# RoPE kernel reworked to 64-row units: tables built on chip, PSUM staging of x, and a new split of work across the engines

A Trainium2 kernel in Tile, reviewed for correctness before it was run.

## The reference

~~~python
import numpy as np
def setup_inputs():
    batch, n_heads, seq, head_dim = (8, 8, 1024, 64)
    freqs = 1.0 / 10000 ** (2 * np.arange(head_dim // 2) / head_dim)
    positions = np.arange(seq)
    angles = np.outer(positions, freqs)
    return {'x': np.random.randn(batch, n_heads, seq, head_dim).astype(np.float32), 'cos_cached': np.cos(angles).astype(np.float32), 'sin_cached': np.sin(angles).astype(np.float32)}
def reference(x: np.ndarray, cos_cached: np.ndarray, sin_cached: np.ndarray) -> np.ndarray:
    half = x.shape[-1] // 2
    x_first, x_second = (x[:, :, :, :half].copy(), x[:, :, :, half:].copy())
    out_first = x_first * cos_cached - x_second * sin_cached
    out_second = x_first * sin_cached + x_second * cos_cached
    return np.concatenate([out_first, out_second], axis=-1).astype(np.float32)
import numpy as _np_drawn
_drawn = setup_inputs
def setup_inputs():
    _np_drawn.random.seed(101391557)
    return _drawn()
~~~

## The kernel before

This version passed the check below.

~~~python
from contextlib import ExitStack
import concourse.bass as bass
import concourse.tile as tile
from concourse import mybir
from concourse._compat import with_exitstack
@with_exitstack
def kernel_body(
    ctx: ExitStack,
    tc: tile.TileContext,
    x: bass.AP,
    cos_cached: bass.AP,
    sin_cached: bass.AP,
    out: bass.AP,
):
    nc = tc.nc
    fp32 = mybir.dt.float32
    TT = mybir.AluOpType
    P = nc.NUM_PARTITIONS
    b, h, seq, hd = x.shape
    half = hd // 2
    R = 32
    F = R * hd
    T = R * half
    Q = seq // R
    reps = P // Q
    n_ch = (b * h * seq) // (R * P)
    G = 512 // half
    assert seq % R == 0 and P % Q == 0 and Q % 32 == 0
    xf = x.rearrange("b h s d -> (b h s d)").rearrange(
        "(c p m) -> c p m", p=P, m=F)
    of = out.rearrange("b h s d -> (b h s d)").rearrange(
        "(c p m) -> c p m", p=P, m=F)
    ctx.enter_context(tc.manual_schedule())
    const = ctx.enter_context(tc.tile_pool(name="const", bufs=1))
    xp = ctx.enter_context(tc.tile_pool(name="xp", bufs=1))
    tv = ctx.enter_context(tc.tile_pool(name="tv", bufs=6))
    tg = ctx.enter_context(tc.tile_pool(name="tg", bufs=1))
    pt = ctx.enter_context(
        tc.tile_pool(name="pt", bufs=1, space=bass.MemoryType.PSUM))
    pa = ctx.enter_context(
        tc.tile_pool(name="pa", bufs=1, space=bass.MemoryType.PSUM))
    cs = const.tile([P, T], fp32, name="cs")
    sn = const.tile([P, T], fp32, name="sn")
    plus = const.tile([P, P], fp32, name="plus")
    minus = const.tile([P, P], fp32, name="minus")
    csp = pt.tile([P, T], fp32, name="csp")
    snp = pt.tile([P, T], fp32, name="snp")
    acc = pa.tile([P, F], fp32, name="acc")
    nc.sync.dma_start(out=sn[0:Q], in_=sin_cached.rearrange("(p n) j -> p (n j)", p=Q))
    nc.scalar.dma_start(out=cs[0:Q], in_=cos_cached.rearrange("(p n) j -> p (n j)", p=Q))
    xt = []
    for first, n in [(0, 1), (1, 1)] + [(c, 2) for c in range(2, n_ch, 2)]:
        t = xp.tile([P, n, F], fp32, name=f"x{first}")
        nc.sync.dma_start(out=t, in_=xf[first:first + n].rearrange("c p m -> p c m"))
        xt += [t[:, i] for i in range(n)]
    nc.gpsimd.memset(plus, 0.0)
    nc.gpsimd.affine_select(out=plus, in_=plus, compare_op=TT.not_equal, fill=1.0,
                            base=0, pattern=[[-1, P]], channel_multiplier=1)
    nc.scalar.mul(minus, plus, -1.0)
    for r in range(reps):
        nc.vector.tensor_copy(out=snp[r * Q:(r + 1) * Q], in_=sn[0:Q])
        nc.scalar.copy(out=csp[r * Q:(r + 1) * Q], in_=cs[0:Q])
    for t in (sn, cs):
        for r in range(1, reps):
            nc.gpsimd.tensor_copy(out=t[r * Q:(r + 1) * Q], in_=t[0:Q])
    def rows(t, n0=0, n1=R):
        return t[:, n0 * hd:n1 * hd].rearrange("p (n k j) -> p n k j", k=2, j=half)
    def tab(t, n0=0, n1=R):
        v = t[:, n0 * half:n1 * half].rearrange("p (n o j) -> p n o j", o=1, j=half)
        return v.to_broadcast([P, n1 - n0, 2, half])
    def products(eng, c, s, ctab, stab):
        xr = rows(xt[c])
        eng.tensor_tensor(out=rows(s), in0=xr, in1=tab(stab), op=TT.mult)
        eng.tensor_tensor(out=xr, in0=xr, in1=tab(ctab), op=TT.mult)
    def sums(eng, c, s, n0, n1):
        xr, sr = rows(xt[c], n0, n1), rows(s, n0, n1)
        eng.tensor_tensor(out=xr[:, :, 0], in0=xr[:, :, 0], in1=sr[:, :, 1], op=TT.subtract)
        eng.tensor_tensor(out=xr[:, :, 1], in0=xr[:, :, 1], in1=sr[:, :, 0], op=TT.add)
    def store(q, c, n0=0, n1=R):
        q.dma_start(out=of[c][:, n0 * hd:n1 * hd], in_=xt[c][:, n0 * hd:n1 * hd])
    def on_pool(c):
        s = tg.tile([P, F], fp32, name="gs")
        products(nc.gpsimd, c, s, cs, sn)
        sums(nc.gpsimd, c, s, 0, R)
        store(nc.sync, c)
    def vector_pool(c, cuts=(0, R)):
        s = tv.tile([P, F], fp32, name="vs")
        products(nc.vector, c, s, csp, snp)
        for n0, n1 in zip(cuts, cuts[1:]):
            sums(nc.gpsimd, c, s, n0, n1)
            store(nc.sync, c, n0, n1)
    def vector_tensor(c):
        s = tv.tile([P, F], fp32, name="vs")
        products(nc.vector, c, s, csp, snp)
        for n0 in range(0, R, G):
            xr, sr = rows(xt[c], n0, n0 + G), rows(s, n0, n0 + G)
            a = acc[:, n0 * hd:(n0 + G) * hd].rearrange("p (k n j) -> p k n j", k=2, j=half)
            for k in range(2):
                nc.tensor.matmul(a[:, k], plus, xr[:, :, k], start=True, stop=False)
                nc.tensor.matmul(a[:, k], plus if k else minus, sr[:, :, 1 - k],
                                 start=False, stop=True)
            nc.scalar.copy(out=xr, in_=a.rearrange("p k n j -> p n k j"))
        store(nc.scalar, c)
    def vector_alone(c):
        products(nc.vector, c, acc, csp, snp)
        sums(nc.vector, c, acc, 0, R)
        store(nc.scalar, c)
    vector_tensor(0)
    on_pool(1)
    vector_pool(2)
    vector_pool(3)
    vector_tensor(4)
    on_pool(6)
    vector_pool(5)
    vector_tensor(7)
    vector_pool(8)
    vector_tensor(9)
    vector_pool(10)
    vector_tensor(11)
    vector_pool(12)
    vector_pool(13)
    vector_pool(14, (0, G, R))
    vector_alone(15)
_INS = ['x', 'cos_cached', 'sin_cached']
_OUTS = [((8, 8, 1024, 64), 'float32')]
def kernel(**inputs):
    import numpy as _np
    import concourse.bacc as _bacc
    import concourse.tile as _tile
    from concourse import mybir as _mybir
    from concourse.bass_utils import run_bass_kernel_spmd as _run
    nc = _bacc.Bacc("TRN2", target_bir_lowering=False, num_devices=1)
    arrays, args = {}, []
    for name in _INS:
        a = _np.ascontiguousarray(inputs[name])
        if a.dtype.kind in "iu":
            a = a.astype(_np.int64)
        arrays[f"in_{name}_dram"] = a
        args.append(nc.dram_tensor(f"in_{name}_dram", a.shape, _mybir.dt.from_np(a.dtype), kind="ExternalInput").ap())
    for i, (shape, dtype) in enumerate(_OUTS):
        dt = _mybir.dt.from_np(_np.dtype(dtype))
        args.append(nc.dram_tensor(f"out_{i}_dram", shape, dt, kind="ExternalOutput").ap())
    with _tile.TileContext(nc) as tc:
        kernel_body(tc, *args)
    r = _run(nc, [arrays], core_ids=[0])
    got = tuple(r.results[0][f"out_{i}_dram"] for i in range(len(_OUTS)))
    return got[0]
~~~

## The change

The kernel now gives each partition 64 consecutive rows, so the input becomes eight 2 MiB units. Each cos/sin table is loaded once onto 32 partitions and spread on chip: a selection matmul makes the even half, a stream shuffle plus quadrant copies the odd half. ScalarE stages x into PSUM in 24-row chunks so that VectorE reads one operand from PSUM and one from SBUF. The sums are divided among GpSimd, TensorE (identity and minus-identity accumulation) and VectorE by a fixed schedule, and the start-up PSUM pools are closed and reopened as two staging buffers and one accumulator.

~~~diff
--- before.py
+++ after.py
@@ -17,111 +17,166 @@
     TT = mybir.AluOpType
     P = nc.NUM_PARTITIONS
     b, h, seq, hd = x.shape
     half = hd // 2
-    R = 32
+    R = 64
     F = R * hd
     T = R * half
-    Q = seq // R
-    reps = P // Q
-    n_ch = (b * h * seq) // (R * P)
-    G = 512 // half
-    assert seq % R == 0 and P % Q == 0 and Q % 32 == 0
+    n_u = (b * h * seq) // (R * P)
+    BK = 512
+    G = BK // half
+    Q = 32
+    H = R // 2
+    C = H * half
+    assert seq == Q * H and n_u == 8 and R == 4 * G and H == 2 * G
     xf = x.rearrange("b h s d -> (b h s d)").rearrange(
-        "(c p m) -> c p m", p=P, m=F)
+        "(u p m) -> u p m", p=P, m=F)
     of = out.rearrange("b h s d -> (b h s d)").rearrange(
-        "(c p m) -> c p m", p=P, m=F)
+        "(u p m) -> u p m", p=P, m=F)
     ctx.enter_context(tc.manual_schedule())
     const = ctx.enter_context(tc.tile_pool(name="const", bufs=1))
     xp = ctx.enter_context(tc.tile_pool(name="xp", bufs=1))
-    tv = ctx.enter_context(tc.tile_pool(name="tv", bufs=6))
+    tv = ctx.enter_context(tc.tile_pool(name="tv", bufs=3))
     tg = ctx.enter_context(tc.tile_pool(name="tg", bufs=1))
-    pt = ctx.enter_context(
-        tc.tile_pool(name="pt", bufs=1, space=bass.MemoryType.PSUM))
-    pa = ctx.enter_context(
-        tc.tile_pool(name="pa", bufs=1, space=bass.MemoryType.PSUM))
     cs = const.tile([P, T], fp32, name="cs")
     sn = const.tile([P, T], fp32, name="sn")
+    sel = const.tile([Q, P], fp32, name="sel")
     plus = const.tile([P, P], fp32, name="plus")
     minus = const.tile([P, P], fp32, name="minus")
-    csp = pt.tile([P, T], fp32, name="csp")
-    snp = pt.tile([P, T], fp32, name="snp")
-    acc = pa.tile([P, F], fp32, name="acc")
-    nc.sync.dma_start(out=sn[0:Q], in_=sin_cached.rearrange("(p n) j -> p (n j)", p=Q))
-    nc.scalar.dma_start(out=cs[0:Q], in_=cos_cached.rearrange("(p n) j -> p (n j)", p=Q))
-    xt = []
-    for first, n in [(0, 1), (1, 1)] + [(c, 2) for c in range(2, n_ch, 2)]:
-        t = xp.tile([P, n, F], fp32, name=f"x{first}")
-        nc.sync.dma_start(out=t, in_=xf[first:first + n].rearrange("c p m -> p c m"))
-        xt += [t[:, i] for i in range(n)]
+    raw = tv.tile([P, F], fp32, name="raw", tag="s")
+    rs, rc = raw[0:Q, 0:C], raw[0:Q, C:2 * C]
+    nc.sync.dma_start(out=rs, in_=sin_cached.rearrange("(q n) j -> q (n j)", q=Q))
+    nc.scalar.dma_start(out=rc, in_=cos_cached.rearrange("(q n) j -> q (n j)", q=Q))
+    xt = [xp.tile([P, F], fp32, name=f"x{u}") for u in range(n_u)]
+    for m0, m1 in ((0, F // 2), (F // 2, F)):
+        nc.sync.dma_start(out=xt[0][:, m0:m1], in_=xf[0][:, m0:m1])
+    for u in range(1, n_u):
+        nc.sync.dma_start(out=xt[u], in_=xf[u])
+    nc.gpsimd.memset(sel, 0.0)
+    s3 = sel.rearrange("q (r j) -> q r j", j=Q // 2)
+    nc.gpsimd.affine_select(out=s3, in_=s3, compare_op=TT.not_equal, fill=1.0,
+                            base=0, pattern=[[0, 2 * P // Q], [-2, Q // 2]],
+                            channel_multiplier=1)
     nc.gpsimd.memset(plus, 0.0)
     nc.gpsimd.affine_select(out=plus, in_=plus, compare_op=TT.not_equal, fill=1.0,
                             base=0, pattern=[[-1, P]], channel_multiplier=1)
     nc.scalar.mul(minus, plus, -1.0)
-    for r in range(reps):
-        nc.vector.tensor_copy(out=snp[r * Q:(r + 1) * Q], in_=sn[0:Q])
-        nc.scalar.copy(out=csp[r * Q:(r + 1) * Q], in_=cs[0:Q])
-    for t in (sn, cs):
-        for r in range(1, reps):
-            nc.gpsimd.tensor_copy(out=t[r * Q:(r + 1) * Q], in_=t[0:Q])
-    def rows(t, n0=0, n1=R):
+    def rows(t, n0, n1):
         return t[:, n0 * hd:n1 * hd].rearrange("p (n k j) -> p n k j", k=2, j=half)
-    def tab(t, n0=0, n1=R):
+    def tab(t, n0, n1):
         v = t[:, n0 * half:n1 * half].rearrange("p (n o j) -> p n o j", o=1, j=half)
         return v.to_broadcast([P, n1 - n0, 2, half])
-    def products(eng, c, s, ctab, stab):
-        xr = rows(xt[c])
-        eng.tensor_tensor(out=rows(s), in0=xr, in1=tab(stab), op=TT.mult)
-        eng.tensor_tensor(out=xr, in0=xr, in1=tab(ctab), op=TT.mult)
-    def sums(eng, c, s, n0, n1):
-        xr, sr = rows(xt[c], n0, n1), rows(s, n0, n1)
-        eng.tensor_tensor(out=xr[:, :, 0], in0=xr[:, :, 0], in1=sr[:, :, 1], op=TT.subtract)
-        eng.tensor_tensor(out=xr[:, :, 1], in0=xr[:, :, 1], in1=sr[:, :, 0], op=TT.add)
-    def store(q, c, n0=0, n1=R):
-        q.dma_start(out=of[c][:, n0 * hd:n1 * hd], in_=xt[c][:, n0 * hd:n1 * hd])
-    def on_pool(c):
-        s = tg.tile([P, F], fp32, name="gs")
-        products(nc.gpsimd, c, s, cs, sn)
-        sums(nc.gpsimd, c, s, 0, R)
-        store(nc.sync, c)
-    def vector_pool(c, cuts=(0, R)):
-        s = tv.tile([P, F], fp32, name="vs")
-        products(nc.vector, c, s, csp, snp)
-        for n0, n1 in zip(cuts, cuts[1:]):
-            sums(nc.gpsimd, c, s, n0, n1)
-            store(nc.sync, c, n0, n1)
-    def vector_tensor(c):
-        s = tv.tile([P, F], fp32, name="vs")
-        products(nc.vector, c, s, csp, snp)
-        for n0 in range(0, R, G):
-            xr, sr = rows(xt[c], n0, n0 + G), rows(s, n0, n0 + G)
-            a = acc[:, n0 * hd:(n0 + G) * hd].rearrange("p (k n j) -> p k n j", k=2, j=half)
-            for k in range(2):
-                nc.tensor.matmul(a[:, k], plus, xr[:, :, k], start=True, stop=False)
-                nc.tensor.matmul(a[:, k], plus if k else minus, sr[:, :, 1 - k],
-                                 start=False, stop=True)
-            nc.scalar.copy(out=xr, in_=a.rearrange("p k n j -> p n k j"))
-        store(nc.scalar, c)
-    def vector_alone(c):
-        products(nc.vector, c, acc, csp, snp)
-        sums(nc.vector, c, acc, 0, R)
-        store(nc.scalar, c)
-    vector_tensor(0)
-    on_pool(1)
-    vector_pool(2)
-    vector_pool(3)
-    vector_tensor(4)
-    on_pool(6)
-    vector_pool(5)
-    vector_tensor(7)
-    vector_pool(8)
-    vector_tensor(9)
-    vector_pool(10)
-    vector_tensor(11)
-    vector_pool(12)
-    vector_pool(13)
-    vector_pool(14, (0, G, R))
-    vector_alone(15)
+    def mul(eng, o, a, t):
+        eng.tensor_tensor(out=o, in0=a, in1=t, op=TT.mult)
+    def sums(eng, o, c, s):
+        eng.tensor_tensor(out=o[:, :, 0], in0=c[:, :, 0], in1=s[:, :, 1], op=TT.subtract)
+        eng.tensor_tensor(out=o[:, :, 1], in0=c[:, :, 1], in1=s[:, :, 0], op=TT.add)
+    sv = {}
+    def s_of(u):
+        if u not in sv:
+            sv[u] = tv.tile([P, F], fp32, name="s", tag="s")
+        return sv[u]
+    def stage(pt, u, n0, n1):
+        nc.scalar.copy(out=pt[:, :(n1 - n0) * hd], in_=xt[u][:, n0 * hd:n1 * hd])
+    def products(pt, u, n0, n1, alone=False):
+        xr, sr, pr = rows(xt[u], n0, n1), rows(s_of(u), n0, n1), rows(pt, 0, n1 - n0)
+        mul(nc.vector, sr, pr, tab(sn, n0, n1))
+        mul(nc.vector, pr if alone else xr, pr, tab(cs, n0, n1))
+        if alone:
+            sums(nc.vector, xr, pr, sr)
+    def on_pool(u, n0, n1):
+        g = tg.tile([P, F // 2], fp32, name="g")
+        xr, gr = rows(xt[u], n0, n1), rows(g, 0, n1 - n0)
+        mul(nc.gpsimd, gr, xr, tab(sn, n0, n1))
+        mul(nc.gpsimd, xr, xr, tab(cs, n0, n1))
+        sums(nc.gpsimd, xr, xr, gr)
+    def pool_sums(u, n0, n1):
+        xr = rows(xt[u], n0, n1)
+        sums(nc.gpsimd, xr, xr, rows(s_of(u), n0, n1))
+    def store(q, u, n0=0, n1=R):
+        q.dma_start(out=of[u][:, n0 * hd:n1 * hd], in_=xt[u][:, n0 * hd:n1 * hd])
+    PS = bass.MemoryType.PSUM
+    with ExitStack() as first:
+        p0, p1, p2 = [first.enter_context(tc.tile_pool(name=n, bufs=1, space=PS))
+                      for n in ("p0", "p1", "p2")]
+        even = [[p0.tile([P, BK], fp32, name="n0"), p0.tile([P, BK], fp32, name="n1")],
+                [p0.tile([P, BK], fp32, name="c0"), p1.tile([P, BK], fp32, name="c1")]]
+        pre = [p1.tile([P, 2 * BK], fp32, name="pre0"), p2.tile([P, 2 * BK], fp32, name="pre1")]
+        for i in range(2):
+            for part, r in zip(even, (rs, rc)):
+                nc.tensor.matmul(part[i], sel, r[:, i * BK:(i + 1) * BK],
+                                 start=True, stop=True)
+        odd = [2 * (i % (Q // 2)) + 1 for i in range(Q)]
+        for t, r in ((sn, rs), (cs, rc)):
+            nc.vector.stream_shuffle(t[0:Q, C:], r, odd)
+        for t, k, eng in ((sn, 1, 0), (sn, 2, 1), (sn, 3, 0), (cs, 1, 1), (cs, 2, 0), (cs, 3, 1)):
+            f = nc.gpsimd.tensor_copy if eng else nc.scalar.copy
+            f(out=t[k * Q:(k + 1) * Q, C:], in_=t[0:Q, C:])
+        for i in range(2):
+            n0, n1 = i * G, (i + 1) * G
+            xr = rows(xt[0], n0, n1)
+            mul(nc.vector, rows(s_of(0), n0, n1), xr, tab(even[0][i], 0, G))
+            mul(nc.vector, xr, xr, tab(even[1][i], 0, G))
+        pool_sums(0, G, H)
+        for i in range(2):
+            stage(pre[i], 0, H + i * G, H + (i + 1) * G)
+        for i in range(2):
+            for t, part in ((sn, even[0]), (cs, even[1])):
+                nc.scalar.copy(out=t[:, i * BK:(i + 1) * BK], in_=part[i])
+        for i in range(2):
+            n0, n1 = H + i * G, H + (i + 1) * G
+            products(pre[i], 0, n0, n1)
+            pool_sums(0, n0, n1)
+    q0, q1, q2 = [ctx.enter_context(tc.tile_pool(name=n, bufs=1, space=PS))
+                  for n in ("q0", "q1", "q2")]
+    st = [q.tile([P, 3 * BK], fp32, name="st") for q in (q0, q1)]
+    acc = q2.tile([P, 2 * BK], fp32, name="acc")
+    a = acc.rearrange("p (k n j) -> p k n j", k=2, j=half)
+    def pe_sums(u, n0):
+        xr, sr = rows(xt[u], n0, n0 + G), rows(s_of(u), n0, n0 + G)
+        for k in range(2):
+            nc.tensor.matmul(a[:, k], plus, xr[:, :, k], start=True, stop=False)
+            nc.tensor.matmul(a[:, k], plus if k else minus, sr[:, :, 1 - k],
+                             start=False, stop=True)
+    def pe_back(u, n0):
+        nc.scalar.copy(out=rows(xt[u], n0, n0 + G), in_=a.rearrange("p k n j -> p n k j"))
+    on_pool(2, 0, 32)
+    on_pool(2, 32, 64)
+    store(nc.sync, 2)
+    cuts = ((0, 24), (24, 48), (48, 64))
+    chunks = [(u, n0, n1) for u in (1, 3, 4, 5, 6, 7) for n0, n1 in cuts]
+    alone = {(1, 48), (5, 48), (7, 24), (7, 48)}
+    on_pe = [(0, 0), (1, 0), (1, 16), (1, 32), (3, 0), (3, 16), (4, 0), (4, 16), (5, 0), (6, 0)]
+    back_after = (0, 1, 3, 5, 6, 8, 10, 11, 13, 15)
+    behind = {
+        0: [(store, nc.scalar, 0)],
+        5: [(store, nc.scalar, 1), (pool_sums, 3, 32, 64)],
+        8: [(store, nc.sync, 3), (pool_sums, 4, 32, 64)],
+        10: [(pool_sums, 5, 16, 48)],
+        11: [(store, nc.sync, 4)],
+        13: [(store, nc.sync, 5), (pool_sums, 6, 16, 48)],
+        14: [(pool_sums, 6, 48, 64)],
+        15: [(store, nc.sync, 6), (pool_sums, 7, 0, 24)],
+        16: [(store, nc.sync, 7, 0, 48)],
+        17: [(store, nc.scalar, 7, 48, 64)],
+    }
+    def put(c):
+        if c < len(chunks):
+            u, n0, n1 = chunks[c]
+            stage(st[c % 2], u, n0, n1)
+    put(0)
+    put(1)
+    pe_sums(*on_pe[0])
+    for c, (u, n0, n1) in enumerate(chunks):
+        products(st[c % 2], u, n0, n1, (u, n0) in alone)
+        put(c + 2)
+        if c in back_after:
+            i = back_after.index(c)
+            pe_back(*on_pe[i])
+            if i + 1 < len(on_pe):
+                pe_sums(*on_pe[i + 1])
+        for f, *args in behind.get(c, ()):
+            f(*args)
 _INS = ['x', 'cos_cached', 'sin_cached']
 _OUTS = [((8, 8, 1024, 64), 'float32')]
 def kernel(**inputs):
     import numpy as _np
~~~

## The check

The check is the build for the chip, then a run in the instruction-level simulator with its race detector on. The run must end, and the outputs must be finite and agree with the reference within bounds. The ways it can end:

A. it passes
B. a data race: two accesses to the same memory (SBUF, PSUM or DRAM) that nothing orders, a PSUM bank conflict among them
C. a semaphore race: a wait that different increments can meet, or an increment or clear that is not ordered with a wait and can change what the wait sees
D. deadlock or hang: instructions wait on each other for ever, whether the build finds the cycle, the simulator stops, or the run times out
E. NaN or inf turns up in an output or on the way
F. wrong values: finite, but they differ from the reference by more than the check allows
G. a read of memory that was never written or still holds another tile's data, or an access out of bounds
H. the build refuses the kernel: no space, an operand or instruction that the hardware rules do not allow, or a check of the builder such as low-precision accumulation
I. the chip stops the program with an error

## The review, before the run

**PSUM handover, the place of least trust.** `p0` holds n0, n1 and c0 (3 banks), `p1` holds c1 and pre0 (1+2), and `p2` holds pre1 (2), which makes 8. After the `with`, `q0` and `q1` take 3 banks each for `st` and `q2` takes 2 for `acc`, again 8. The new tiles lie over the old ones, so `put(0)`, `put(1)` and the first `pe_sums` must wait for the VectorE and ScalarE accesses of the closed pools. The code has no explicit wait; Tile's releases, which depend on every accessor, must supply it. All old accesses come earlier in program order, so no cycle arises.

**Two readers of one bank.** VectorE reads `even` in `mul(..., tab(even[0][i], 0, G))`, and ScalarE later reads the same banks in `nc.scalar.copy(out=t[:, i * BK:...], in_=part[i])`. The Trainium skill's PSUM page says that even read against read collides. Tile orders same-bank pairs within a tensor. ScalarE also has `stage(pre[i], ...)` ahead of these copies, which needs the later half of x0. Every small tile owns a whole bank.

**Tables.** Partition p needs positions (p mod 16)·64+n. `rs[q]` holds positions 32q..32q+31, so the halves are q=2(p mod 16) and that plus one.
- `sel` is 1 where q−2j=0 with p=16r+j, which gives the even row. The matmul is K=32, M=128, N=512, one bank each, `start=True`.
- `odd` is 2(i mod 16)+1, a gather within one quadrant. The six copies fill quadrants 1 to 3 of both tables.
- Every byte of `sn` and `cs` is written before it is read.

**Slots of tag "s" (3).** The order is raw, s0, s1, s3, s4, s5, s6, s7.
- s3 (chunk 3) takes raw's slot; raw was last read by the matmuls and shuffles.
- s4 (chunk 6) takes s0's; last read is `pe_sums(0,0)` before the loop.
- s5 (chunk 9) takes s1's; last read is `pe_sums(1,32)` after chunk 3.
- s6 (chunk 12) takes s3's; last read is `pe_sums(3,16)` after chunk 6.
- s7 (chunk 15) takes s4's; last read is `pe_sums(4,16)` after chunk 10.

No tile is touched after its successor's first write, so there is no slot deadlock. `g` is reused only along GpSimd's own order.

**Row coverage.**
- Unit 0: PE 0–16, Pool 16–64.
- Unit 1: PE 0–48, alone 48–64.
- Unit 2: Pool, both halves.
- Units 3 and 4: PE 0–32, Pool 32–64.
- Unit 5: PE 0–16, Pool 16–48, alone 48–64.
- Unit 6: PE 0–16, Pool 16–48 and 48–64.
- Unit 7: Pool 0–24, alone 24–64.

Each row is summed once. Every `pe_sums` follows its products; the tight one is (1,16), rows 16–32, issued after chunk 1 wrote 24–48. Ten `back_after` entries match ten `on_pe` entries. Every store follows the last `pe_back` of its unit: 0 at chunk 0, 1 at 5, 3 at 8, 4 at 11, 5 at 13, 6 at 15.

**Staging.** 24 rows × 64 = 1536 columns, exactly `3 * BK`. `put(c + 2)` follows `products` on the same buffer, a tracked WAR. The stage read of x precedes the overwrite, because the products consume the staged copy.

**Operand rules.** Each VectorE multiply or sum has at most one PSUM input. GpSimd touches only SBUF. DVE inputs start at partition 0. `a[:, k]` is one bank, so each accumulation group has its own.

**Space.** const 17.5 KiB, xp 128, tv 48, tg 8: 201.5 KiB against about 208 usable.

**Signs and numerics.** k=0 is x1·cos + minus·(x2·sin); k=1 adds x1·sin. All fp32, with the same identity trick as before. The in-place `alone` path keeps sin products in `sr` before overwriting `pr`.

**Left over.** `stream_shuffle` is new here; its argument order and mask direction (output i takes input mask[i]) are assumed to follow the usual out, in convention. `sel.rearrange` directly on a tile is also new.

Chances: A 81%, B 5%, C 1%, D 3%, E 1%, F 3%, G 2%, H 4%, I 0%.
Forecast: A.

## The result

The version passed the check. It also gave the right result on a Trainium2 chip.

## Why

The run passed and the chip gave the right result. No run with a part left out is shown, so the reasons below come from reading the code, and the slips are not run.

**Closed and reopened PSUM pools.** `p0`, `p1` and `p2` hold 3, 3 and 2 banks. `q0`, `q1` and `q2` hold 3, 3 and 2 again, so all eight banks are reused. Every access to the old tiles stands before the end of `with ExitStack() as first:`. Every access to `st` and `acc` stands after it. Waits across the handover can therefore only point backwards in the code, which leaves no cycle through the handover as long as each engine runs in code order. The race detector found nothing unordered. Which mechanism placed the waits, and which bank each new tile got, is not shown.

**Staging buffers.** `stage(st[c % 2], u, n0, n1)` is called for chunk c+2 after `products(st[c % 2], ...)` of chunk c. With `put(c + 2)` above `products`, chunk 0 would find 16 rows of chunk 2 in the first 1024 columns of `st[0]`. Tile follows code order, so that would give finite wrong values, not a race.

**TensorE sums against 24-row chunks.** `cuts = ((0, 24), (24, 48), (48, 64))` does not line up with groups of 16 rows. `pe_sums(1, 16)` needs rows 16–32, which come from chunks 0 and 1. `back_after = (0, 1, 3, ...)` issues it after chunk 1. One chunk earlier, rows 24–32 of unit 1's `s` tile would not have been written. That tile is the first user of the third slot, so TensorE would have read unwritten memory.

**Accumulator.** `a[:, k]` is 16·32 = 512 fp32, one bank per group. The Trainium skill's PSUM page says that a group's first matmul clears the written-bits of its whole bank. A second group opened in the same bank and quadrants would spoil the first one if that were still open; here each pair of matmuls closes in its own bank. `pe_back` reads `acc` before the next `pe_sums` writes it, in code order.

**Three slots of tag "s".** The first writes come in the order raw, units 0, 1, 3, 4, 5, 6, 7. Each tile's last reader stands before the first write of the tile three places on. For unit 1's tile, the last reader is `pe_sums(1, 32)` after chunk 3, and unit 5's first write is in chunk 9.

Suppose that call, together with the `pe_back` just before it and all later `pe_back` and `pe_sums` calls, stood after chunk 9 instead. With the tiles of units 1, 3 and 4 still holding the three slots, VectorE in chunk 9 would wait for TensorE's read. TensorE would wait for the preceding `pe_back`, which on ScalarE follows `put(11)`. That `put` would wait for VectorE's chunk 9, which closes a cycle, since no slot is free.

**Tables.** A partition holds positions (p mod 16)·64+n. `pattern=[[0, 2 * P // Q], [-2, Q // 2]]` puts the ones of `sel` at q = 2j, so the matmul yields the even rows. `odd` lists 2(i mod 16)+1 for the second half. Without the `+ 1`, columns from `C` on would carry positions 32 too low, which is finite and wrong.

`odd` names each source twice, so only a gather fills all 32 rows. Read as a scatter it would leave the even rows unwritten.

**PSUM operands.** Unit 0's first half reads `x` from SBUF and the tables from PSUM. Staged chunks read `x` from PSUM and `sn`, `cs` from SBUF. The `alone` sums read `pr` from PSUM and `sr` from SBUF. The same skill page says that a second PSUM input reads as zeros on VectorE without an error.

The evidence does not settle how near the result lies to the bounds, or how exactly fp32 table values pass through the selection matmul.

## On a chip

The check counts a PSUM bank conflict as a race, and none was reported. A simulator pass leaves open what state earlier kernels left in the written-bits, which the skill's PSUM page says persist across kernels; every accumulation group here opens with `start=True`, so it does not build on that state. The chip run reported right values for this version; how often it was run, and beside what other work, is not shown.

## The review in hindsight

The forecast was right. What decided it was walking `chunks`, `on_pe`, `back_after` and `behind` together. "Each row is summed once" and "the tight one is (1,16), rows 16–32, issued after chunk 1 wrote 24–48" closed the likeliest source of wrong values or unwritten reads. The slot list for tag "s" closed the likeliest deadlock in the same way.

Two places were left weaker than they needed to be. The review says of `stream_shuffle` that its mask direction is "assumed to follow the usual out, in convention". The list `odd` shows more: it repeats each source, so a gather is the only reading that fills `t[0:Q, C:]`.

The rule of one PSUM input was stated without naming the three operand patterns: tables in PSUM for unit 0's first half, staged `x` for the chunks, and `pr` with `sr` in the `alone` sums. The claim holds for each of them.

## What to carry to other kernels

When a hand-written schedule cuts one unit into chunks for one engine and into groups of another size for the next, write out the row range of each call and check that every group starts only after the last chunk it overlaps. For a rotating tag, list the tiles by first write and check that each tile's last reader stands in the code before the first write of the tile that takes its slot. When data is moved to PSUM so that VectorE reads one operand there, check every later VectorE instruction for a second PSUM input, which the Trainium skill's PSUM page says reads as zeros without an error.
